# A change to a kernel

A Trainium2 kernel in raw Bass. Each change is traced through the code before it is run; then its result is given, and at the end why.

## The inputs

From the reference program:

~~~python
D_MODEL = 1024
BATCH = 1
SEQ = 1024
DEPTH = 2
DEC_BATCH = 1
DEC_SEQ = 256
PAST_LEN = 128
GRID_W = 64
HD = 64
H_A = 4
Q_LORA = 256
KV_LORA = 128
NOPE_A = 64
ROPE_A = 32
V_A = 64
H_B = 4
DIL_PATTERNS = ((128, 1), (512, 4), (2048, 16))
N_BUCKETS = 32
MAX_DISTANCE = 1024
H_C = 8
KV_C = 2
D_MIX = H_A * V_A + H_B * HD + H_C * HD
IN_SIZES = (Q_LORA, KV_LORA, ROPE_A, H_B * HD, H_B * HD, H_B * HD, H_C * HD, KV_C * HD, KV_C * HD)
N_IN = sum(IN_SIZES)
D_FF = 2816
CONV_W = 3
Q_BLOCK = 128
ROPE_THETA = 10000.0
EPS = 1e-6
kernel_name = 'hybrid_parallel_encoder'
_drawn_inputs = setup_inputs
def setup_inputs(seed: int = 0) -> dict:
    key = jax.random.key(seed)
    ks = jax.random.split(key, 20)
    f32 = jnp.float32
    def nrm(k, shape, scale):
        return jax.random.normal(k, shape, f32) * scale
    def gain(k, shape):
        return 1.0 + 0.05 * jax.random.normal(k, shape, f32)
    return {
        'x_prompt': nrm(ks[0], (BATCH, SEQ, D_MODEL), 1.0),
        'x_sample': nrm(ks[1], (DEC_BATCH, DEC_SEQ, D_MODEL), 1.0),
        'rel_bias': nrm(ks[2], (N_BUCKETS, H_B), 0.5),
        'norm_mix_pre': gain(ks[3], (DEPTH, D_MODEL)),
        'norm_mix_post': gain(ks[4], (DEPTH, D_MODEL)),
        'w_in': nrm(ks[5], (DEPTH, D_MODEL, N_IN), D_MODEL ** -0.5),
        'q_lora_norm': gain(ks[6], (DEPTH, Q_LORA)),
        'w_uq': nrm(ks[7], (DEPTH, Q_LORA, H_A * (NOPE_A + ROPE_A)), Q_LORA ** -0.5),
        'kv_norm': gain(ks[8], (DEPTH, KV_LORA)),
        'w_ukv': nrm(ks[9], (DEPTH, KV_LORA, H_A * (NOPE_A + V_A)), KV_LORA ** -0.5),
        'c_q_norm': gain(ks[10], (DEPTH, HD)),
        'c_k_norm': gain(ks[11], (DEPTH, HD)),
        'w_out': nrm(ks[12], (DEPTH, D_MIX, D_MODEL), D_MIX ** -0.5),
        'norm_ffn_pre': gain(ks[13], (DEPTH, D_MODEL)),
        'norm_ffn_post': gain(ks[14], (DEPTH, D_MODEL)),
        'w_up': nrm(ks[15], (DEPTH, D_MODEL, 2 * D_FF), D_MODEL ** -0.5),
        'conv_w': nrm(ks[16], (DEPTH, CONV_W, 2 * D_FF), CONV_W ** -0.5),
        'conv_b': nrm(ks[17], (DEPTH, 2 * D_FF), 0.01),
        'w_down': nrm(ks[18], (DEPTH, D_FF, D_MODEL), D_FF ** -0.5),
    }
def setup_inputs(seed=0):
    import zlib
    import numpy as np
    out = dict(_drawn_inputs(seed))
    spreads = {}
    factors = {'conv_b': 4.592}
    for name, (base, spread) in spreads.items():
        noise = np.random.default_rng([zlib.crc32(name.encode()), seed]).standard_normal(out[name].shape)
        drawn = base * np.exp(spread * noise) if base else spread * noise
        out[name] = __import__('jax').numpy.asarray(drawn.astype(out[name].dtype))
    for name, factor in factors.items():
        out[name] = (out[name] * factor).astype(out[name].dtype)
    return out
~~~

## The kernel

This version passes the check below. Parts that the changes do not touch are left out, as marked.

~~~python
import math
from contextlib import ExitStack
import numpy as np
import concourse.bass as bass
from concourse import mybir
from concourse.alu_op_type import AluOpType as ALU
F32 = mybir.dt.float32
F32R = mybir.dt.float32r
ACT = mybir.ActivationFunctionType
AX = mybir.AxisListType
P = 128
D = 1024
DEPTH = 2
SEGS = ((0, 1024), (1024, 256))
T = 1280
BLOCKS = ((0, 512), (512, 512), (1024, 256))
KC = D // P
NT = T // P
H_A, H_B, H_C = 4, 4, 8
HEADS = H_A + H_B + H_C
D_FF = 2816
# ... lines 22 to 24 left out
N_DIST = 2048
XO_EARLY = 5
GW = 1920
LOG_SET = "natural_log_exp_and_others"
QAN, QAR, KAN, KAR, VA = 0, 256, 384, 640, 672
QB, KB, VB = 928, 1184, 1440
# ... lines 31 to 36 stand in the diff
    at = [(nc.sbuf_base + 31) // 32 * 32]
    def take(name, shape, dt=F32):
        t = nc.alloc_sbuf_tensor_at(name, shape, dt, offset=at[0])
        at[0] += 4 * int(np.prod(shape[1:]))
        at[0] = (at[0] + 31) // 32 * 32
        return t
    c.ident = take("ident", [P, P])
    c.ident_r = take("ident_r", [P, P], F32R)
    c.ones = take("ones", [P, P])
# ... lines 46 to 53 stand in the diff
    c.hl = take("hl", [P, KC, T], F32R)
    raw_at = at[0]
    c.raw = [take(f"raw{i}", [P, KC, P]) for i in range(2)]
    wh_at = at[0]
    c.wh = [take(f"wh{i}", [P, KC, P], F32R) for i in range(2)]
    c.wl = [take(f"wl{i}", [P, KC, P], F32R) for i in range(2)]
# ... lines 60 to 69 left out
    at[0] = cb_at
# ... lines 71 to 73 left out
    at[0] = wh_at
    c.mlp_sq = [take(f"mlp_sq{i}", [P, 512]) for i in range(2)]
    at[0] = after_y
    c.out_sq = [take(f"out_sq{i}", [P, 512]) for i in range(2)]
    at[0] = after_y
# ... lines 79 to 81 left out
    at[0] = cb_at
    c.tmp = [take(f"tmp{i}", [P, T]) for i in range(3)]
    at[0] = wh_at
    c.xsq = [take(f"xsq{i}", [P, T]) for i in range(2)]
    c.lnt = take("lnt", [P, T])
    assert at[0] <= arena
# ... lines 88 to 95 stand in the diff
    c.line = take("line", [4, N_DIST])
    c.rel = take("rel", [32, H_B])
    at[0] = arena
    c.stage = [take(f"stage{i}", [P, T]) for i in range(3)]
# ... lines 100 to 102 left out
    c.psq = [take(f"psq{i}", [P, T]) for i in range(2)]
# ... lines 104 to 109 left out
    at[0] = after_common
    c.rot = [take(f"rot{i}", [P, T]) for i in range(2)]
    c.st2 = [take(f"st2_{i}", [P, T]) for i in range(2)]
    at[0] = arena
# ... lines 114 to 126 left out
    at[0] = raw_at
# ... lines 128 to 139 left out
def bank(c, b, w=512, rows=slice(0, P), off=0):
    return c.ps[rows, b * 512 + off:b * 512 + off + w]
def end_phase(nc, sems):
    nums = [s.num for s in sems]
    nc.multi_engine_barrier(list(nc.engines), sems_to_clear=range(min(nums), max(nums) + 1))
def product(pe, out, pairs):
    for k, (wh, wl, xh, xl) in enumerate(pairs):
        pe.matmul(out, wh, xh, start=(k == 0), stop=False)
# ... lines 148 to 158 stand in the diff
def build_tables(nc, c):
    with ExitStack() as ex:
        def sem(name):
            return ex.enter_context(nc.semaphore(name))
        loaded, products, added, stored, const = sem("loaded"), sem("products"), sem("added"), sem("stored"), sem("const")
        with nc.Block() as block:
            @block.sync
            def _(sp):
                for dst, src in ((c.onehot[:], c.d_onehot), (c.logc[:], c.d_logc), (c.rel[:], c.rel_bias),
                                 (c.ident[:], c.d_ident), (c.ones[:], c.d_ones), (c.block_ones[:], c.d_block_ones),
                                 (c.perm_c[:], c.d_perm_c), (c.perm_a[:], c.d_perm_a)):
                    sp.dma_start(dst, src).then_inc(loaded, 16)
# ... lines 171 to 179 stand in the diff
                for j in range(4):
                    pe.matmul(bank(c, j, rows=slice(0, H_B)), c.rel[:], c.onehot[:, 512 * j:512 * j + 512],
# ... lines 182 to 191 left out
def roots(act, c, sum_banks, sums_ready, logged, root):
    for b, (t0, w) in enumerate(BLOCKS):
        act.wait_ge(sums_ready, b + 1)
        act.activation(c.lnt[:, t0:t0 + w], bank(c, sum_banks + b, w), ACT.Ln, scale=1.0 / D, bias=c.eps[:]).then_inc(logged, 1)
        act.wait_ge(logged, b + 1)
        act.activation(c.r[:, t0:t0 + w], c.lnt[:, t0:t0 + w], ACT.Exp, scale=-0.5).then_inc(root, 1)
def turn_input(nc, c):
    TB = 5
    with ExitStack() as ex:
        def sem(name):
            return ex.enter_context(nc.semaphore(name))
        arrived = [sem(f"arrived{i}") for i in range(4)]
        turned, copied, stored = sem("turned"), sem("copied"), sem("stored")
        squared, summed, logged, root = sem("squared"), sem("summed"), sem("logged"), sem("root")
        xsq = [t[:, 0:D].rearrange("p (k t) -> p k t", k=KC) for t in c.xsq]
        with nc.Block() as block:
            @block.sync
            def _(sp):
                for t in range(NT):
                    if t >= 4:
# ... lines 212 to 221 stand in the diff
                    b = (0, 0, 0, 0, 1, 1, 1, 1, 2, 2)[t]
                    pe.wait_ge(squared, t + 1)
                    for k in range(KC):
                        last = pe.matmul(bank(c, TB + b, P, off=t * P - BLOCKS[b][0]), c.ones[:], xsq[t % 2][:, k, :],
# ... lines 226 to 261 left out
def turn_output(nc, c):
    with ExitStack() as ex:
        def sem(name):
            return ex.enter_context(nc.semaphore(name))
        stored = [sem(f"stored{i}") for i in range(4)]
        turned, copied = sem("turned"), sem("copied")
        with nc.Block() as block:
# ... lines 269 to 286 left out
            def _(sp):
                for t in range(NT):
                    sp.wait_ge(copied, 2 * t + 2)
                    dst = c.y_prompt[0, t * P:(t + 1) * P, :] if t < 8 else c.y_sample[0, (t - 8) * P:(t - 7) * P, :]
                    sp.dma_start(dst, c.tok[t % 4][:]).then_inc(stored[t % 4], 16)
# ... lines 292 to 331 stand in the diff
    with ExitStack() as ex:
        def sem(name):
            return ex.enter_context(nc.semaphore(name))
        late, summed, logged, root = sem("late"), sem("summed"), sem("logged"), sem("root")
        scaled, added_pool, added_dve = sem("scaled"), sem("added_pool"), sem("added_dve")
        squared, sq_read, new_summed, new_logged, new_root, stored = (sem("squared"), sem("sq_read"), sem("new_summed"),
                                                                      sem("new_logged"), sem("new_root"), sem("stored"))
# ... lines 339 to 343 left out
        with nc.Block() as block:
# ... lines 345 to 391 left out
            def _(pool):
                for k in range(KC):
                    if k not in ON_DVE:
                        pool.wait_ge(scaled, k + 1)
                        if k >= XO_EARLY:
                            pool.wait_ge(late, 16 * (KC - XO_EARLY))
# ... lines 398 to 412 stand in the diff
            @block.scalar
            def _(act):
# ... lines 415 to 425 stand in the diff
                            dve.wait_ge(lo_dve, ON_DVE.index(k - 3) + 1)
                        else:
                            dve.wait_ge(lo_pool, k - 2 - sum(j < k - 3 for j in ON_DVE))
                    dve.scalar_tensor_tensor(out=c.tmp[k % 3][:], in0=c.y[:, k, :], scalar=c.gain[:, gain + k:gain + k + 1],
# ... lines 430 to 455 stand in the diff
    wide = {4: lambda t: t[:].rearrange("p k n -> p (k n)")[:, 0:2 * H_A * HQ],
# ... lines 457 to 459 left out
    with ExitStack() as ex:
        def sem(name):
            return ex.enter_context(nc.semaphore(name))
        raw_arrived = [sem("raw_arrived0"), sem("raw_arrived1")]
        w_hi, w_lo, w_used = sem("w_hi"), sem("w_lo"), sem("w_used")
# ... lines 465 to 468 left out
        stored = [sem(f"stored{i}") for i in range(3)]
        with nc.Block() as block:
            @block.sync
# ... lines 472 to 490 stand in the diff
                sp.dma_start(c.s_z[QAR:QAR + P, :], c.stage[1][:]).then_inc(stored[1], 16)
                for j in range(2, 8):
                    sp.wait_ge(evacuated, 4 + j)
                    row = outs[j - 1][3]
                    sp.dma_start(c.s_z[row:row + P, :], c.stage[j % 3][:]).then_inc(stored[j % 3], 16)
# ... lines 496 to 498 left out
            def _(pe):
                def aux(x, lhs_rhs, rows, w):
# ... lines 501 to 504 left out
                    for k, (lhs, rhs) in enumerate(lhs_rhs):
# ... lines 506 to 520 stand in the diff
                for b, (t0, w) in enumerate(BLOCKS):
                    aux(3 + b, [(c.ones[:], c.psq[0][:, t0:t0 + w])], slice(0, P), w)
                pe.wait_ge(evacuated, 4)
                for b, (t0, w) in enumerate(BLOCKS):
# ... lines 525 to 531 stand in the diff
                    pairs = [tuple(wide[unit](t[unit % 2])[:, i * row_len + col:i * row_len + col + P] for t in (c.wh, c.wl)) + (k,)
                             for i, k in enumerate(chunks)]
                    for b, (t0, w) in enumerate(BLOCKS):
                        last = product(pe, bank(c, 3 * (m % 2) + b, w),
# ... lines 536 to 544 left out
            def _(act):
                act.preload_act_table_set(LOG_SET)
                def sums(x, b, width):
# ... lines 548 to 550 left out
                        act.wait_ge(normed, 2)
# ... lines 552 to 559 stand in the diff
                            sums(b, b, 256)
                    act.wait_ge(w_used, n + 1)
                    if n == 2:
                        act.wait_ge(aux_done, 3)
# ... lines 564 to 574 stand in the diff
# ... lines 575 to 577 left out
                act.activation(c.lath[:, 2, :], c.lat[2][:], ACT.Copy).then_inc(lat_hi, 1)
                for j in range(1, 8):
                    m = 3 + j
                    act.wait_ge(unit_done, j)
# ... lines 582 to 593 stand in the diff
# ... lines 594 to 596 left out
                pool.tensor_tensor(c.psq[1][0:32, :], c.stage[0][0:32, :], c.cos[0:32, :], ALU.mult).then_inc(cos_done, 1)
                pool.wait_ge(lat_hi, 3)
                pool.tensor_tensor(c.latl[:, 2, :], c.lat[2][:], c.lath[:, 2, :].bitcast(F32), ALU.subtract).then_inc(lat_lo, 1)
# ... lines 600 to 605 stand in the diff
                    dve.scalar_tensor_tensor(out=c.lat[i][:], in0=c.lat[i][:], scalar=c.gain[:, gain:gain + 1], in1=c.pr[:],
# ... lines 607 to 628 left out
def head_projections(nc, c, L):
    UNITS = 12
    rows = [QB, QB + P, KB, KB + P, VB, VB + P, QC, QC + P, QC + 2 * P, QC + 3 * P, KC_ROW, VC]
    ROPED = range(6, 11)
    with ExitStack() as ex:
        def sem(name):
            return ex.enter_context(nc.semaphore(name))
        raw_arrived = [sem("raw_arrived0"), sem("raw_arrived1")]
        w_hi, w_lo, w_used = sem("w_hi"), sem("w_lo"), sem("w_used")
        tables, evacuated, squared, unit_sum, turned = sem("tables"), sem("evacuated"), sem("squared"), sem("unit_sum"), sem("turned")
        sum_read, turn_read, root, cos_done, added, roped = (sem("sum_read"), sem("turn_read"), sem("root"), sem("cos_done"),
                                                             sem("added"), sem("roped"))
        stored = [sem(f"stored{i}") for i in range(3)]
        with nc.Block() as block:
            @block.sync
            def _(sp):
                sp.dma_start(c.cos[:], c.d_cos_c).then_inc(tables, 16)
                sp.dma_start(c.sin[:], c.d_sin_c).then_inc(tables, 16)
                def store(n):
                    if n in ROPED:
                        sp.wait_ge(roped, n - 5)
# ... lines 650 to 658 stand in the diff
                    store(n)
                for i in range(3):
# ... lines 661 to 683 stand in the diff
                def roots(n):
                    r = n - 6
                    for b, (t0, w) in enumerate(BLOCKS):
                        x = 3 * r + b
                        act.wait_ge(unit_sum, x + 1)
                        if r >= 1:
                            act.wait_ge(roped, r)
# ... lines 691 to 698 stand in the diff
                        act.wait_ge(stored[n % 3], 16 * (n // 3))
                    if n in ROPED:
                        if n >= 8:
                            act.wait_ge(unit_sum, 3 * (n - 7))
                        act.activation(c.psq[n % 2][:], unit_psum(c, n % 2), ACT.Square).then_inc(squared, 1)
                        g = G_CK if n == 10 else G_CQ
                        act.activation(c.stage[n % 3][:], unit_psum(c, n % 2), ACT.Identity, scale=c.gain[:, g:g + 1]).then_inc(evacuated, 1)
# ... lines 706 to 722 stand in the diff
                            pool.wait_ge(roped, n - 7)
                        pool.tensor_tensor(c.st2[n % 2][:], c.stage[n % 3][:], c.cos[:], ALU.mult).then_inc(cos_done, 1)
# ... lines 725 to 741 left out
def attention(nc, c):
    STEPS = []
    for half in range(2):
# ... lines 745 to 799 left out
        def sem(name):
            return ex.enter_context(nc.semaphore(name))
# ... lines 802 to 808 left out
        scored, exp_done, lo_pool, lo_dve, pv_done = sem("scored"), sem("exp_done"), sem("lo_pool"), sem("lo_dve"), sem("pv_done")
        ln_done, rden_done, scaled, out_hi, out_lo = sem("ln_done"), sem("rden_done"), sem("scaled"), sem("out_hi"), sem("out_lo")
# ... lines 811 to 1131 left out
        def sem(name):
            return ex.enter_context(nc.semaphore(name))
        raw_arrived = [sem("raw_arrived0"), sem("raw_arrived1")]
        w_hi, w_lo, w_used, evacuated = sem("w_hi"), sem("w_lo"), sem("w_used"), sem("evacuated")
# ... lines 1136 to 1182 left out
def gated_mlp(nc, c, L):
    DOWN_BANKS = [3, 4, 5, 6, 7] * 4 + [3, 4, 6, 7]
    def first(i):
        return 4 + 6 * (i - 1)
    with ExitStack() as ex:
        def sem(name):
            return ex.enter_context(nc.semaphore(name))
        raw_arrived = [sem("raw_arrived0"), sem("raw_arrived1")]
        w_hi, w_lo, w_used = sem("w_hi"), sem("w_lo"), sem("w_used")
        centred, shifted, gelu_done, gated, act_hi, act_lo = (sem("centred"), sem("shifted"),
            sem("gelu_done"), sem("gated"), sem("act_hi"), sem("act_lo"))
# ... lines 1194 to 1222 stand in the diff
                sp.wait_ge(act_lo, 2 * FF_PAIRS)
                for k in range(XO_EARLY):
                    sp.dma_start(c.xo[k][:], c.s_x[:, k, :]).then_inc(residual, 16)
# ... lines 1226 to 1240 stand in the diff
                        if u == 0:
                            pe.wait_ge(shifted, 4 * it)
                        elif u == 3 and wait:
# ... lines 1244 to 1246 left out
                        last = product(pe, bank(c, DOWN_BANKS[u], w),
                                       [(c.wh[s][:, o, :], c.wl[s][:, o, :], c.ah[:, k, t0:t0 + w], c.al[:, k, t0:t0 + w])
                                        for k, s in enumerate(slots)])
                        if u == 23:
# ... lines 1251 to 1258 stand in the diff
                up(n, 1, 4, 0)
# ... lines 1260 to 1263 left out
                with pe.Fori(2, FF_PAIRS) as i:
# ... lines 1265 to 1267 left out
                    up(n + 3, 1, 4 * i + 1, 1, downs=i)
                    up(n + 4, 2, 4 * i + 2, 0)
# ... lines 1270 to 1276 stand in the diff
            @block.scalar
            def _(act):
                def centre(i, unit, used):
                    act.wait_ge(w_used, used)
                    j = i * 2 + unit // 2 + (unit % 2) * (D_FF // P)
                    act.activation(c.cb[unit][:], unit_psum(c, unit % 2), ACT.Identity, scale=c.conv[:, 1, bass.ds(j, 1)],
                                   bias=c.conv[:, 3, bass.ds(j, 1)]).then_inc(centred, 1)
                def gelu(i, k):
                    act.wait_ge(shifted, i * 4 + 2 * k + 1)
                    act.activation(c.cb[2 * k][:], c.cb[2 * k][:], ACT.Gelu_apprx_tanh).then_inc(gelu_done, 1)
# ... lines 1287 to 1294 stand in the diff
                gelu(0, 0)
# ... lines 1296 to 1327 left out
                                   ACT.Square).then_inc(squared, 1)
# ... lines 1329 to 1343 stand in the diff
                lo(5, 2, 1)
# ... lines 1345 to 1410 left out
def encoder(nc, c):
    c.s_x = nc.dram_tensor("residual", (P, KC, T), F32, kind="Internal").ap()
    c.s_z = nc.dram_tensor("heads", (Z_ROWS, T), F32, kind="Internal").ap()
    c.s_line = nc.dram_tensor("distance_lines", (H_B, N_DIST), F32, kind="Internal").ap()
# ... lines 1415 to 1430 stand in the diff
def rope_tables(positions, n_freq):
# ... lines 1432 to 1444 left out
    half, exact = 16, 8
# ... lines 1446 to 1470 left out
def kernel(**inputs):
# ... lines 1472 to 1476 left out
    def declare(name, a):
        a = np.ascontiguousarray(a)
        arrays[name] = a
        return nc.dram_tensor(name, a.shape, mybir.dt.from_np(a.dtype), kind="ExternalInput").ap()
    (c.x_prompt, c.x_sample, c.rel_bias, c.norm_mix_pre, c.norm_mix_post, c.w_in, c.q_lora_norm, c.w_uq, c.kv_norm, c.w_ukv,
     c.c_q_norm, c.c_k_norm, c.w_out, c.norm_ffn_pre, c.norm_ffn_post, c.w_up, c.conv_w, c.conv_b, c.w_down) = [
# ... lines 1483 to 1487 left out
    c.y_prompt = nc.dram_tensor("y_prompt", (1, 1024, D), F32, kind="ExternalOutput").ap()
    c.y_sample = nc.dram_tensor("y_sample", (1, 256, D), F32, kind="ExternalOutput").ap()
# ... lines 1490 to 1492 left out
~~~

## The check

Each version is built for the chip and then run in the instruction-level simulator with its race detector on. The run must end, and the outputs must be finite and agree with the reference within bounds. A version can fail by a data race, a semaphore race, a deadlock, NaN or inf, wrong values, a read of memory that it has not written, or a refusal by the build. The simulator fills memory that was never written with NaN and refuses most reads of bytes that still belong to an earlier tile.

## Change 1, to the kernel above

~~~diff
--- before.py
+++ after.py
@@ -31,6 +31,7 @@
 QC, KC_ROW, VC = 1696, 2208, 2336
 Z_ROWS = 2464
 G_MIX_PRE, G_MIX_POST, G_FFN_PRE, G_FFN_POST, G_QL, G_KV, G_CQ, G_CK, N_GAINS = 0, 8, 16, 24, 32, 34, 35, 36, 37
+N_PARAMS = N_GAINS + 4 * (2 * D_FF // P)
 class Ctx:
     pass
 def place_buffers(nc, c):
@@ -46,8 +47,10 @@
     c.block_ones = take("block_ones", [P, P])
     c.perm_c = take("perm_c", [P, P])
     c.perm_a = take("perm_a", [P, P])
-    c.gain = take("gain", [P, N_GAINS])
-    c.conv = take("conv", [P, 4, 2 * D_FF // P])
+    c.params = take("params", [P, N_PARAMS])
+    c.gain = c.params[:, 0:N_GAINS]
+    c.conv = c.params[:, N_GAINS:].rearrange("p (t j) -> p t j", t=4)
+    c.all_params = take("all_params", [P, DEPTH * N_PARAMS])
     c.eps = take("eps", [P, 1])
     h_at = at[0]
     c.hh = take("hh", [P, KC, T], F32R)
@@ -88,8 +91,8 @@
     at[0] = cb_at
     c.tok = [take(f"tok{i}", [P, D]) for i in range(4)]
     at[0] = after_y
-    c.gain_rows = take("gain_rows", [N_GAINS, P])
-    c.conv_rows = take("conv_rows", [2 * D_FF // P, 4, P])
+    c.gain_rows = [take(f"gain_rows{i}", [N_GAINS, P]) for i in range(DEPTH)]
+    c.conv_rows = [take(f"conv_rows{i}", [2 * D_FF // P, 4, P]) for i in range(DEPTH)]
     at[0] = after_y
     c.onehot = take("onehot", [32, N_DIST])
     c.logc = take("logc", [4, N_DIST])
@@ -148,11 +151,13 @@
         pe.matmul(out, wh, xl, start=False, stop=False)
         last = pe.matmul(out, wl, xh, start=False, stop=(k == len(pairs) - 1))
     return last
-def project(pe, c, slot, half):
+def project(pe, c, slot, half, after_block=None):
     for b, (t0, w) in enumerate(BLOCKS):
         last = product(pe, bank(c, 3 * half + b, w),
                        [(c.wh[slot][:, k, :], c.wl[slot][:, k, :], c.hh[:, k, t0:t0 + w], c.hl[:, k, t0:t0 + w])
                         for k in range(KC)])
+        if after_block and b < 2:
+            after_block(b)
     return last
 def unit_psum(c, half, t0=0, t1=T, rows=slice(0, P)):
     return c.ps[rows, half * 1536 + t0:half * 1536 + t1]
@@ -171,9 +176,6 @@
                 sp.wait_ge(added, 4)
                 sp.dma_start(c.s_line, c.line[:]).then_inc(stored, 16)
                 sp.wait_ge(stored, 16)
-                for h in range(H_B):
-                    sp.dma_start(c.s_lines[h], bass.AP(tensor=c.s_line.tensor, offset=h * N_DIST, ap=[[0, P], [1, N_DIST]])).then_inc(stored, 16)
-                sp.wait_ge(stored, 16 * (1 + H_B))
             @block.tensor
             def _(pe):
                 pe.wait_ge(loaded, 16 * 8)
@@ -212,10 +214,12 @@
                         sp.wait_ge(turned, 2 * (t - 3))
                     src = c.x_prompt[0, t * P:(t + 1) * P, :] if t < 8 else c.x_sample[0, (t - 8) * P:(t - 7) * P, :]
                     sp.dma_start(c.tok[t % 4][:], src).then_inc(arrived[t % 4], 16)
+                for h in range(H_B):
+                    sp.dma_start(c.s_lines[h], bass.AP(tensor=c.s_line.tensor, offset=h * N_DIST, ap=[[0, P], [1, N_DIST]])).then_inc(stored, 16)
                 sp.wait_ge(copied, 2 * NT)
                 for k in range(KC // 2):
                     sp.dma_start(c.s_x[:, k, :], c.y[:, k, :]).then_inc(stored, 16)
-                sp.wait_ge(stored, 16 * (KC // 2))
+                sp.wait_ge(stored, 16 * (H_B + KC // 2))
             @block.tensor
             def _(pe):
                 def sums(t):
@@ -292,40 +296,42 @@
                 for i in range(4):
                     sp.wait_ge(stored[i], 16 * ((NT - 1 - i) // 4 + 1))
         end_phase(nc, stored + [turned, copied])
-def load_params(nc, c, L):
+def load_params(nc, c):
+    nj = 2 * D_FF // P
     with ExitStack() as ex:
         def sem(name):
             return ex.enter_context(nc.semaphore(name))
         loaded, turned, copied = sem("loaded"), sem("turned"), sem("copied")
-        nj = 2 * D_FF // P
         with nc.Block() as block:
             @block.sync
             def _(sp):
-                n = 0
-                for ap, row, rows in ((c.norm_mix_pre, G_MIX_PRE, 8), (c.norm_mix_post, G_MIX_POST, 8),
-                                      (c.norm_ffn_pre, G_FFN_PRE, 8), (c.norm_ffn_post, G_FFN_POST, 8),
-                                      (c.q_lora_norm, G_QL, 2), (c.kv_norm, G_KV, 1)):
-                    sp.dma_start(c.gain_rows[row:row + rows, :],
-                                 ap[bass.ds(L, 1), :].rearrange("a (r p) -> (a r) p", p=P)).then_inc(loaded, 16)
-                for ap, row in ((c.c_q_norm, G_CQ), (c.c_k_norm, G_CK)):
-                    for half in range(2):
-                        sp.dma_start(c.gain_rows[row:row + 1, 64 * half:64 * half + 64], ap[bass.ds(L, 1), :]).then_inc(loaded, 16)
-                for t in range(3):
-                    sp.dma_start(c.conv_rows[:, t, :], c.conv_w[bass.ds(L, 1), t, :].rearrange("a (j p) -> (a j) p", p=P)).then_inc(loaded, 16)
-                sp.dma_start(c.conv_rows[:, 3, :], c.conv_b[bass.ds(L, 1), :].rearrange("a (j p) -> (a j) p", p=P)).then_inc(loaded, 16)
+                for i in range(DEPTH):
+                    for ap, row, rows in ((c.norm_mix_pre, G_MIX_PRE, 8), (c.norm_mix_post, G_MIX_POST, 8),
+                                          (c.norm_ffn_pre, G_FFN_PRE, 8), (c.norm_ffn_post, G_FFN_POST, 8),
+                                          (c.q_lora_norm, G_QL, 2), (c.kv_norm, G_KV, 1)):
+                        sp.dma_start(c.gain_rows[i][row:row + rows, :],
+                                     ap[i:i + 1, :].rearrange("a (r p) -> (a r) p", p=P)).then_inc(loaded, 16)
+                    for ap, row in ((c.c_q_norm, G_CQ), (c.c_k_norm, G_CK)):
+                        for half in range(2):
+                            sp.dma_start(c.gain_rows[i][row:row + 1, 64 * half:64 * half + 64], ap[i:i + 1, :]).then_inc(loaded, 16)
+                    sp.dma_start(c.conv_rows[i][:, 0:3, :], c.conv_w[i].rearrange("t (j p) -> j t p", p=P)).then_inc(loaded, 16)
+                    sp.dma_start(c.conv_rows[i][:, 3, :], c.conv_b[i:i + 1, :].rearrange("a (j p) -> (a j) p", p=P)).then_inc(loaded, 16)
             @block.tensor
             def _(pe):
-                pe.wait_ge(loaded, 16 * 14)
-                pe.transpose(bank(c, 0, N_GAINS), c.gain_rows[:], c.ident[0:N_GAINS, 0:N_GAINS]).then_inc(turned, 1)
-                for t in range(4):
-                    last = pe.transpose(bank(c, 1, nj, off=t * nj), c.conv_rows[:, t, :], c.ident[0:nj, 0:nj])
-                last.then_inc(turned, 1)
+                pe.wait_ge(loaded, 16 * 12 * DEPTH)
+                for i in range(DEPTH):
+                    pe.transpose(bank(c, 2 * i, N_GAINS), c.gain_rows[i][:], c.ident[0:N_GAINS, 0:N_GAINS]).then_inc(turned, 1)
+                    for t in range(4):
+                        last = pe.transpose(bank(c, 2 * i + 1, nj, off=t * nj), c.conv_rows[i][:, t, :], c.ident[0:nj, 0:nj])
+                    last.then_inc(turned, 1)
             @block.vector
             def _(dve):
-                dve.wait_ge(turned, 1)
-                dve.tensor_copy(c.gain[:], bank(c, 0, N_GAINS)).then_inc(copied, 1)
-                dve.wait_ge(turned, 2)
-                dve.tensor_copy(c.conv[:], bank(c, 1, 4 * nj).rearrange("p (t j) -> p t j", t=4)).then_inc(copied, 1)
+                for i in range(DEPTH):
+                    at = i * N_PARAMS
+                    dve.wait_ge(turned, 2 * i + 1)
+                    dve.tensor_copy(c.all_params[:, at:at + N_GAINS], bank(c, 2 * i, N_GAINS)).then_inc(copied, 1)
+                    dve.wait_ge(turned, 2 * i + 2)
+                    dve.tensor_copy(c.all_params[:, at + N_GAINS:at + N_PARAMS], bank(c, 2 * i + 1, 4 * nj)).then_inc(copied, 1)
         end_phase(nc, [loaded, turned, copied])
 def add_normed(nc, c, gain):
     ON_DVE = (2, 4, 6)
@@ -398,15 +404,19 @@
                         pool.tensor_tensor(c.y[:, k, :], c.y[:, k, :], c.xo[k][:], ALU.add).then_inc(added_pool, 1)
         end_phase(nc, [late, summed, logged, root, scaled, added_pool, added_dve, squared, sq_read, new_summed, new_logged,
                        new_root, stored])
-def split_normed(nc, c, gain):
+def split_normed(nc, c, L, gain, next_unit):
     ON_DVE = (1, 4, 6)
     with ExitStack() as ex:
         def sem(name):
             return ex.enter_context(nc.semaphore(name))
         scaled, hi_done, lo_pool, lo_dve, stored = sem("scaled"), sem("hi_done"), sem("lo_pool"), sem("lo_dve"), sem("stored")
+        raw_arrived, w_hi, w_lo, unit1_lo = sem("raw_arrived"), sem("w_hi"), sem("w_lo"), sem("unit1_lo")
+        params = sem("params")
         with nc.Block() as block:
             @block.sync
             def _(sp):
+                for i in range(2):
+                    sp.dma_start(c.raw[i][:], next_unit(i)).then_inc(raw_arrived, 16)
                 for k in range(KC // 2, KC):
                     sp.dma_start(c.s_x[:, k, :], c.y[:, k, :]).then_inc(stored, 16)
                 sp.wait_ge(stored, 16 * (KC // 2))
@@ -415,11 +425,17 @@
                 for k in range(KC):
                     act.wait_ge(scaled, k + 1)
                     act.activation(c.hh[:, k, :], c.tmp[k % 3][:], ACT.Copy).then_inc(hi_done, 1)
+                    if k in (4, 5):
+                        act.wait_ge(raw_arrived, 32)
+                        act.activation(c.wh[k - 4][:], c.raw[k - 4][:], ACT.Copy).then_inc(w_hi, 1)
             @block.vector
             def _(dve):
                 def low(k):
                     dve.wait_ge(hi_done, k + 1)
                     dve.tensor_tensor(c.hl[:, k, :], c.tmp[k % 3][:], c.hh[:, k, :].bitcast(F32), ALU.subtract).then_inc(lo_dve, 1)
+                if gain == G_MIX_PRE:
+                    dve.tensor_copy(c.params[:], c.all_params[:, bass.ds(L * N_PARAMS, N_PARAMS)]).then_inc(params, 1)
+                    dve.wait_ge(params, 1)
                 for k in range(KC):
                     if k >= 3:
                         if k - 3 in ON_DVE:
@@ -430,26 +446,35 @@
                                              in1=c.r[:], op0=ALU.mult, op1=ALU.mult).then_inc(scaled, 1)
                     if k - 1 in ON_DVE:
                         low(k - 1)
+                dve.wait_ge(w_hi, 2)
+                dve.tensor_tensor(c.wl[1][:], c.raw[1][:], c.wh[1][:].bitcast(F32), ALU.subtract).then_inc(unit1_lo, 1)
             @block.gpsimd
             def _(pool):
                 for k in range(KC):
                     if k not in ON_DVE:
                         pool.wait_ge(hi_done, k + 1)
                         pool.tensor_tensor(c.hl[:, k, :], c.tmp[k % 3][:], c.hh[:, k, :].bitcast(F32), ALU.subtract).then_inc(lo_pool, 1)
-        end_phase(nc, [scaled, hi_done, lo_pool, lo_dve, stored])
+                pool.wait_ge(w_hi, 1)
+                pool.tensor_tensor(c.wl[0][:], c.raw[0][:], c.wh[0][:].bitcast(F32), ALU.subtract).then_inc(w_lo, 1)
+        end_phase(nc, [scaled, hi_done, lo_pool, lo_dve, stored, raw_arrived, w_hi, w_lo, unit1_lo, params])
 def w_in_chunk(c, L, col):
     return c.w_in[bass.ds(L, 1), :, col:col + P].rearrange("a (k p) n -> p (a k) n", p=P)
-def load_weights(sp, c, n, dst, src, raw_arrived, w_lo):
-    if n >= 2:
-        sp.wait_ge(w_lo, n - 1)
+def head_unit(c, L, n):
+    return w_in_chunk(c, L, 416 + P * n if n < 6 else 1184 + P * (n - 6))
+def up_unit(c, L, i, unit):
+    col = (i * 2 + unit // 2) * P + (unit % 2) * D_FF
+    return c.w_up[bass.ds(L, 1), :, bass.ds(col, P)].rearrange("a (k p) n -> p (a k) n", p=P)
+def load_weights(sp, c, n, dst, src, raw_arrived, w_lo, ready=0):
+    if n >= 2 + ready:
+        sp.wait_ge(w_lo, n - 1 - ready)
     sp.dma_start(dst, src).then_inc(raw_arrived[n % 2], 16)
-def split_hi(act, c, n, raw_arrived, w_used, w_hi, part=lambda t: t[:], arrivals=None):
-    act.wait_ge(raw_arrived[n % 2], 16 * (arrivals or n // 2 + 1))
+def split_hi(act, c, n, raw_arrived, w_used, w_hi, part=lambda t: t[:], arrivals=None, ready=0):
+    act.wait_ge(raw_arrived[n % 2], 16 * ((arrivals or n // 2 + 1) - ready // 2))
     if n >= 2:
         act.wait_ge(w_used, n - 1)
     act.activation(part(c.wh[n % 2]), part(c.raw[n % 2]), ACT.Copy).then_inc(w_hi, 1)
-def split_lo(pool, c, n, w_hi, w_lo, part=lambda t: t[:]):
-    pool.wait_ge(w_hi, n + 1)
+def split_lo(pool, c, n, w_hi, w_lo, part=lambda t: t[:], ready=0):
+    pool.wait_ge(w_hi, n + 1 - ready)
     pool.tensor_tensor(part(c.wl[n % 2]), part(c.raw[n % 2]), part(c.wh[n % 2]).bitcast(F32), ALU.subtract).then_inc(w_lo, 1)
 def latent_projections(nc, c, L):
     HQ, HV = 96, 128
@@ -472,19 +497,22 @@
             def _(sp):
                 sp.dma_start(c.cos[:], c.d_cos_a).then_inc(tables, 16)
                 sp.dma_start(c.sin[:], c.d_sin_a).then_inc(tables, 16)
-                for n in range(4):
-                    load_weights(sp, c, n, c.raw[n % 2][:], w_in_chunk(c, L, P * n), raw_arrived, w_lo)
-                sp.wait_ge(w_lo, 3)
+                for n in (2, 3):
+                    load_weights(sp, c, n, c.raw[n % 2][:], w_in_chunk(c, L, P * n), raw_arrived, w_lo, 2)
+                sp.wait_ge(w_lo, 1)
                 for k in range(2):
                     src = c.w_uq[bass.ds(L, 1), k * P:k * P + P, :].rearrange("a p (h n) -> (a p) h n", h=H_A)
                     dst = wide[4](c.raw[0]).rearrange("p (k n) -> p k n", k=2)[:, k, :]
                     sp.dma_start(dst[:, 0:P].rearrange("p (h n) -> p h n", h=H_A), src[:, :, 64:96]).then_inc(raw_arrived[0], 16)
                     sp.dma_start(dst[:, P:3 * P].rearrange("p (h n) -> p h n", h=H_A), src[:, :, 0:64]).then_inc(raw_arrived[0], 16)
-                sp.wait_ge(w_lo, 4)
+                sp.wait_ge(w_lo, 2)
                 src = c.w_ukv[bass.ds(L, 1), :, :].rearrange("a p (h n) -> (a p) h n", h=H_A)
                 for part in range(2):
                     dst = wide[5](c.raw[1])[:, 256 * part:256 * part + 256].rearrange("p (h n) -> p h n", h=H_A)
                     sp.dma_start(dst, src[:, :, 64 * part:64 * part + 64]).then_inc(raw_arrived[1], 16)
+                for i in range(2):
+                    sp.wait_ge(w_lo, 3 + i)
+                    sp.dma_start(c.raw[i][:], head_unit(c, L, i)).then_inc(raw_arrived[i], 16)
                 sp.wait_ge(roped, 1)
                 sp.dma_start(c.s_z[KAR:KAR + 32, :], c.stage[0][0:32, :]).then_inc(stored[0], 16)
                 sp.wait_ge(roped, 2)
@@ -506,15 +534,15 @@
                         last = pe.matmul(bank(c, 6 + x % 2, w, rows), lhs, rhs, start=(k == 0), stop=(k == len(lhs_rhs) - 1))
                     last.then_inc(aux_done, 1)
                 for n in range(3):
-                    pe.wait_ge(w_lo, n + 1)
                     if n >= 2:
+                        pe.wait_ge(w_lo, n - 1)
                         pe.wait_ge(evacuated, n - 1)
                     last = project(pe, c, n % 2, n % 2)
                     last.then_inc(w_used, 1)
                 pe.wait_ge(squared, 2)
                 for b, (t0, w) in enumerate(BLOCKS):
                     aux(b, [(c.ones[:], c.psq[i][:, t0:t0 + w]) for i in range(2)], slice(0, P), w)
-                pe.wait_ge(w_lo, 4)
+                pe.wait_ge(w_lo, 2)
                 pe.wait_ge(evacuated, 2)
                 project(pe, c, 1, 1).then_inc(w_used, 1)
                 pe.wait_ge(squared, 3)
@@ -525,7 +553,7 @@
                     aux(6 + b, [(c.perm_a[0:32, 0:32], c.stage[0][0:32, t0:t0 + w])], slice(0, 32), w)
                 for j, (unit, col, chunks, row) in enumerate(outs):
                     m = 4 + j
-                    pe.wait_ge(w_lo, unit + 1)
+                    pe.wait_ge(w_lo, unit - 1)
                     pe.wait_ge(lat_lo, 1 + max(chunks))
                     pe.wait_ge(evacuated, m - 1)
                     row_len = H_A * (HQ if unit == 4 else HV)
@@ -552,8 +580,6 @@
                     act.activation(c.pln[:, t0:t0 + w], bank(c, 6 + x % 2, w), ACT.Ln, scale=1.0 / width, bias=c.eps[:]).then_inc(aux_read_act, 1)
                     act.wait_ge(aux_read_act, x + 1)
                     act.activation(c.pr[:, t0:t0 + w], c.pln[:, t0:t0 + w], ACT.Exp, scale=-0.5).then_inc(root, 1)
-                split_hi(act, c, 0, raw_arrived, w_used, w_hi)
-                split_hi(act, c, 1, raw_arrived, w_used, w_hi)
                 for n in range(3):
                     if n == 2:
                         for b in range(3):
@@ -564,11 +590,11 @@
                     act.activation(c.psq[n % 2][:], unit_psum(c, n % 2), ACT.Square).then_inc(squared, 1)
                     act.activation(c.lat[n][:], unit_psum(c, n % 2), ACT.Copy).then_inc(evacuated, 1)
                     if n < 2:
-                        split_hi(act, c, n + 2, raw_arrived, w_used, w_hi)
-                split_hi(act, c, 4, raw_arrived, w_used, w_hi, wide[4], 6)
+                        split_hi(act, c, n + 2, raw_arrived, w_used, w_hi, ready=2)
+                split_hi(act, c, 4, raw_arrived, w_used, w_hi, wide[4], 6, 2)
                 act.wait_ge(w_used, 4)
                 act.activation(c.stage[0][0:32, :], unit_psum(c, 1, rows=slice(0, 32)), ACT.Copy).then_inc(evacuated, 1)
-                split_hi(act, c, 5, raw_arrived, w_used, w_hi, wide[5], 4)
+                split_hi(act, c, 5, raw_arrived, w_used, w_hi, wide[5], 4, 2)
                 for i in range(2):
                     act.wait_ge(normed, i + 1)
                     act.activation(c.lath[:, i, :], c.lat[i][:], ACT.Copy).then_inc(lat_hi, 1)
@@ -582,12 +608,16 @@
                     if j >= 3:
                         act.wait_ge(stored[j % 3], 16 * (j // 3))
                     act.activation(c.stage[j % 3][:], unit_psum(c, m % 2), ACT.Copy).then_inc(evacuated, 1)
+                    if j in (3, 7):
+                        i = j // 4
+                        act.wait_ge(raw_arrived[i], 16 * (6, 4)[i])
+                        act.activation(c.wh[i][:], c.raw[i][:], ACT.Copy).then_inc(w_hi, 1)
             @block.gpsimd
             def _(pool):
-                for n in range(4):
-                    split_lo(pool, c, n, w_hi, w_lo)
-                split_lo(pool, c, 4, w_hi, w_lo, wide[4])
-                split_lo(pool, c, 5, w_hi, w_lo, wide[5])
+                for n in (2, 3):
+                    split_lo(pool, c, n, w_hi, w_lo, ready=2)
+                split_lo(pool, c, 4, w_hi, w_lo, wide[4], 2)
+                split_lo(pool, c, 5, w_hi, w_lo, wide[5], 2)
                 for i in range(2):
                     pool.wait_ge(lat_hi, i + 1)
                     pool.tensor_tensor(c.latl[:, i, :], c.lat[i][:], c.lath[:, i, :].bitcast(F32), ALU.subtract).then_inc(lat_lo, 1)
@@ -600,6 +630,9 @@
                 pool.wait_ge(evacuated, 5)
                 pool.wait_ge(roped, 1)
                 pool.tensor_tensor(c.psq[1][:], c.stage[1][:], c.cos[:], ALU.mult).then_inc(cos_done, 1)
+                for i in range(2):
+                    pool.wait_ge(w_hi, 5 + i)
+                    pool.tensor_tensor(c.wl[i][:], c.raw[i][:], c.wh[i][:].bitcast(F32), ALU.subtract).then_inc(w_lo, 1)
             @block.vector
             def _(dve):
                 def scale_latent(i, gain):
@@ -650,9 +683,8 @@
                     else:
                         sp.wait_ge(evacuated, n + 1)
                     sp.dma_start(c.s_z[rows[n]:rows[n] + P, :], c.stage[n % 3][:]).then_inc(stored[n % 3], 16)
-                for n in range(UNITS):
-                    col = 416 + P * n if n < 6 else 1184 + P * (n - 6)
-                    load_weights(sp, c, n, c.raw[n % 2][:], w_in_chunk(c, L, col), raw_arrived, w_lo)
+                for n in range(2, UNITS):
+                    load_weights(sp, c, n, c.raw[n % 2][:], head_unit(c, L, n), raw_arrived, w_lo, 2)
                     if n >= 4:
                         store(n - 4)
                 for n in range(UNITS - 4, UNITS):
@@ -661,23 +693,25 @@
                     sp.wait_ge(stored[i], 16 * 4)
             @block.tensor
             def _(pe):
-                def norm_and_turn(n):
+                def norm_and_turn(n, b):
                     r = n - 6
+                    t0, w = BLOCKS[b]
                     pe.wait_ge(evacuated, n + 1)
-                    for b, (t0, w) in enumerate(BLOCKS):
-                        if 3 * r + b >= 1:
-                            pe.wait_ge(sum_read, 3 * r + b)
-                        pe.matmul(bank(c, 6, w), c.block_ones[:], c.psq[n % 2][:, t0:t0 + w], start=True, stop=True).then_inc(unit_sum, 1)
-                        if 3 * r + b >= 1:
-                            pe.wait_ge(turn_read, 3 * r + b)
-                        pe.matmul(bank(c, 7, w), c.perm_c[:], c.stage[n % 3][:, t0:t0 + w], start=True, stop=True).then_inc(turned, 1)
+                    if 3 * r + b >= 1:
+                        pe.wait_ge(sum_read, 3 * r + b)
+                    pe.matmul(bank(c, 6, w), c.block_ones[:], c.psq[n % 2][:, t0:t0 + w], start=True, stop=True).then_inc(unit_sum, 1)
+                    if 3 * r + b >= 1:
+                        pe.wait_ge(turn_read, 3 * r + b)
+                    pe.matmul(bank(c, 7, w), c.perm_c[:], c.stage[n % 3][:, t0:t0 + w], start=True, stop=True).then_inc(turned, 1)
                 for n in range(UNITS):
-                    pe.wait_ge(w_lo, n + 1)
                     if n >= 2:
+                        pe.wait_ge(w_lo, n - 1)
                         pe.wait_ge(evacuated, n - 1)
-                    project(pe, c, n % 2, n % 2).then_inc(w_used, 1)
                     if n - 1 in ROPED:
-                        norm_and_turn(n - 1)
+                        project(pe, c, n % 2, n % 2, lambda b: norm_and_turn(n - 1, b)).then_inc(w_used, 1)
+                        norm_and_turn(n - 1, 2)
+                    else:
+                        project(pe, c, n % 2, n % 2).then_inc(w_used, 1)
             @block.scalar
             def _(act):
                 act.preload_act_table_set(LOG_SET)
@@ -691,8 +725,6 @@
                         act.activation(c.pln[:, t0:t0 + w], bank(c, 6, w), ACT.Ln, scale=1.0 / 64, bias=c.eps[:]).then_inc(sum_read, 1)
                         act.wait_ge(sum_read, x + 1)
                         act.activation(c.pr[:, t0:t0 + w], c.pln[:, t0:t0 + w], ACT.Exp, scale=-0.5).then_inc(root, 1)
-                split_hi(act, c, 0, raw_arrived, w_used, w_hi)
-                split_hi(act, c, 1, raw_arrived, w_used, w_hi)
                 for n in range(UNITS):
                     act.wait_ge(w_used, n + 1)
                     if n >= 3:
@@ -706,17 +738,15 @@
                     else:
                         act.activation(c.stage[n % 3][:], unit_psum(c, n % 2), ACT.Copy, scale=0.125 if n < 2 else 1.0).then_inc(evacuated, 1)
                     if n + 2 < UNITS:
-                        split_hi(act, c, n + 2, raw_arrived, w_used, w_hi)
+                        split_hi(act, c, n + 2, raw_arrived, w_used, w_hi, ready=2)
                     if n - 1 in ROPED:
                         roots(n - 1)
             @block.gpsimd
             def _(pool):
-                split_lo(pool, c, 0, w_hi, w_lo)
-                split_lo(pool, c, 1, w_hi, w_lo)
                 pool.wait_ge(tables, 32)
                 for n in range(UNITS):
                     if n + 2 < UNITS:
-                        split_lo(pool, c, n + 2, w_hi, w_lo)
+                        split_lo(pool, c, n + 2, w_hi, w_lo, ready=2)
                     if n in ROPED:
                         pool.wait_ge(evacuated, n + 1)
                         if n >= 8:
@@ -1194,29 +1224,25 @@
         down_done, down_added, cleared, left = sem("down_done"), sem("down_added"), sem("cleared"), sem("left")
         squared, summed, residual = sem("squared"), sem("summed"), sem("residual")
         with nc.Block() as block:
-            def up_src(i, unit):
-                col = (i * 2 + unit // 2) * P + (unit % 2) * D_FF
-                return c.w_up[bass.ds(L, 1), :, bass.ds(col, P)].rearrange("a (k p) n -> p (a k) n", p=P)
             def down_src(i, k):
                 return c.w_down[bass.ds(L, 1), bass.ds((i * 2 + k) * P, P), :].rearrange("a p n -> p (a n)")
             @block.sync
             def _(sp):
-                def load(n, parity, src, flat=False):
-                    sp.wait_ge(w_lo, n - 1)
+                def load(n, parity, src, flat=False, wait=True):
+                    if wait:
+                        sp.wait_ge(w_lo, n - 3)
                     dst = c.raw[parity][:].rearrange("p k n -> p (k n)") if flat else c.raw[parity][:]
                     sp.dma_start(dst, src).then_inc(raw_arrived[parity], 16)
-                sp.dma_start(c.raw[0][:], up_src(0, 0)).then_inc(raw_arrived[0], 16)
-                sp.dma_start(c.raw[1][:], up_src(0, 1)).then_inc(raw_arrived[1], 16)
-                load(2, 0, up_src(0, 2))
-                load(3, 1, up_src(0, 3))
+                load(2, 0, up_unit(c, L, 0, 2), wait=False)
+                load(3, 1, up_unit(c, L, 0, 3), wait=False)
                 with sp.Fori(1, FF_PAIRS) as i:
                     n = first(i)
-                    load(n, 0, up_src(i, 0))
+                    load(n, 0, up_unit(c, L, i, 0))
                     load(n + 1, 1, down_src(i - 1, 0), True)
                     load(n + 2, 0, down_src(i - 1, 1), True)
-                    load(n + 3, 1, up_src(i, 1))
-                    load(n + 4, 0, up_src(i, 2))
-                    load(n + 5, 1, up_src(i, 3))
+                    load(n + 3, 1, up_unit(c, L, i, 1))
+                    load(n + 4, 0, up_unit(c, L, i, 2))
+                    load(n + 5, 1, up_unit(c, L, i, 3))
                 n = first(FF_PAIRS)
                 load(n, 0, down_src(FF_PAIRS - 1, 0), True)
                 load(n + 1, 1, down_src(FF_PAIRS - 1, 1), True)
@@ -1226,15 +1252,16 @@
                 sp.wait_ge(residual, 16 * XO_EARLY)
             @block.tensor
             def _(pe):
-                def up(n, slot, m, half, wait=True, downs=None):
-                    pe.wait_ge(w_lo, n + 1)
+                def up(n, slot, m, half, wait=True, downs=None, ready=True):
+                    if ready:
+                        pe.wait_ge(w_lo, n - 1)
                     if downs is not None:
                         pe.wait_ge(down_added, downs * 24 - 2)
                     if wait:
                         pe.wait_ge(shifted, m - 1)
                     project(pe, c, slot, half).then_inc(w_used, 1)
                 def down(n, slots, it, wait=True):
-                    pe.wait_ge(w_lo, n + 2)
+                    pe.wait_ge(w_lo, n)
                     pe.wait_ge(act_lo, it * 2)
                     for u in range(24):
                         o, (t0, w) = u // 3, BLOCKS[u % 3]
@@ -1251,8 +1278,8 @@
                             last.then_inc(w_used, 2)
                         else:
                             last.then_inc(down_done, 1)
-                up(0, 0, 0, 0, False)
-                up(1, 1, 1, 1, False)
+                up(0, 0, 0, 0, False, ready=False)
+                up(1, 1, 1, 1, False, ready=False)
                 up(2, 2, 2, 0)
                 up(3, 0, 3, 1)
                 n = first(1)
@@ -1270,7 +1297,7 @@
                     up(n + 5, 0, 4 * i + 3, 1)
                 down(first(FF_PAIRS), (1, 2), FF_PAIRS)
             def split(act, n, slot, parity, raws, wait=True):
-                act.wait_ge(raw_arrived[parity], 16 * raws)
+                act.wait_ge(raw_arrived[parity], 16 * (raws - 1))
                 if wait:
                     act.wait_ge(w_used, n - 2)
                 act.activation(c.wh[slot][:], c.raw[parity][:], ACT.Copy).then_inc(w_hi, 1)
@@ -1287,8 +1314,6 @@
                 def hi(i, k):
                     act.wait_ge(gated, i * 2 + k + 1)
                     act.activation(c.ah[:, k, :], c.cb[2 * k][:], ACT.Copy).then_inc(act_hi, 1)
-                split(act, 0, 0, 0, 1, False)
-                split(act, 1, 1, 1, 1, False)
                 split(act, 2, 2, 0, 2, False)
                 centre(0, 0, 1)
                 split(act, 3, 0, 1, 2)
@@ -1329,15 +1354,13 @@
             @block.gpsimd
             def _(pool):
                 def lo(n, slot, parity):
-                    pool.wait_ge(w_hi, n + 1)
+                    pool.wait_ge(w_hi, n - 1)
                     pool.tensor_tensor(c.wl[slot][:], c.raw[parity][:], c.wh[slot][:].bitcast(F32), ALU.subtract).then_inc(w_lo, 1)
                 def act_low(i, k):
                     pool.wait_ge(act_hi, i * 2 + k + 1)
                     pool.tensor_tensor(c.al[:, k, :], c.cb[2 * k][:], c.ah[:, k, :].bitcast(F32), ALU.subtract).then_inc(act_lo, 1)
-                lo(0, 0, 0)
-                lo(1, 1, 1)
+                lo(2, 2, 0)
                 pool.memset(c.y[:], 0.0).then_inc(cleared, 1)
-                lo(2, 2, 0)
                 lo(3, 0, 1)
                 lo(4, 1, 0)
                 act_low(0, 0)
@@ -1415,16 +1438,16 @@
     c.s_lines = nc.dram_tensor("distance_tables", (H_B, P, N_DIST), F32, kind="Internal").ap()
     place_buffers(nc, c)
     build_tables(nc, c)
+    load_params(nc, c)
     turn_input(nc, c)
     with nc.Fori(0, DEPTH) as L:
-        load_params(nc, c, L)
-        split_normed(nc, c, G_MIX_PRE)
+        split_normed(nc, c, L, G_MIX_PRE, lambda i: w_in_chunk(c, L, P * i))
         latent_projections(nc, c, L)
         head_projections(nc, c, L)
         attention(nc, c)
         output_projection(nc, c, L)
         add_normed(nc, c, G_MIX_POST)
-        split_normed(nc, c, G_FFN_PRE)
+        split_normed(nc, c, L, G_FFN_PRE, lambda i: up_unit(c, L, 0, i))
         gated_mlp(nc, c, L)
         add_normed(nc, c, G_FFN_POST)
     turn_output(nc, c)
~~~

### Trace

1. The hunks in order:
- `N_PARAMS`, `place_buffers`: `params`, with `gain` and `conv` as views, plus `all_params`; two `gain_rows` and two `conv_rows`.
- `project`: gains `after_block`, called after blocks 0 and 1.
- `build_tables` / `turn_input`: the four `s_lines` copies move, with `stored`.
- `load_params`: both layers at once, banks 0 to 3.
- `split_normed`: loads `raw`, splits units 0 and 1 into `wh`/`wl`, copies `params`.
- `load_weights`, `split_hi`, `split_lo`: a `ready` offset.
- `latent_projections`: starts at unit 2, prefetches two head units.
- `head_projections`: starts at unit 2; `norm_and_turn` runs per block inside `project`.
- `gated_mlp`: counts shifted by 2. `encoder`: new call order.

2. Parameters. `N_PARAMS` = 37 + 4*44 = 213. Growth is about 1.7 KB per partition; the total cannot be formed from the printed lines. The row buffers take 2*512 + 2*2048 = 5120 bytes at `after_y`, less than `onehot` alone (8192) at the same place. DMAs per layer: 6 + 4 + 1 + 1 = 12, and PE waits `16 * 12 * DEPTH`. Does DVE read a bank PE is writing? Layer 0 uses banks 0 and 1, layer 1 uses 2 and 3, and each copy waits for its own `turned` count 1 to 4. Closed by `dve.wait_ge(turned, 2 * i + 2)`.

3. Lines tables. `s_line` is complete at `sp.wait_ge(stored, 16)` in the previous phase. In `turn_input` there are 4 + 4 DMAs on `stored`, and the wait is `16 * (H_B + KC // 2)` = 128. Closed.

4. `split_normed`. Both raw loads count on `raw_arrived`, and ACT waits for the full 32 before either split. Pool waits `w_hi` 1 and DVE waits `w_hi` 2 before reading raw and wh. The parameter copy writes `params`, which the same engine then reads as a scalar. The Trainium skill's VectorE page says the automatic DRAIN does not make a same-engine read after write safe and that a semaphore removes the stale read, and `dve.wait_ge(params, 1)` supplies one. The dynamic read covers 0:213 or 213:426 of 426 columns. Whether `c.r` overlaps `raw` rests on lines left out.

5. `latent_projections`, `raw_arrived[0]`: unit 2 gives 16, four `w_uq` DMAs give 80, head unit 0 gives 96. The waits are 16*(2-1) = 16, 16*(6-1) = 80 and 16*6 = 96. `raw_arrived[1]`: 16, then 48, then 64; the waits are 16, 16*(4-1) = 48 and 64. They agree. `w_lo`: units 2, 3, 4, 5 give 1 to 4, and PE waits `unit - 1` = 3 or 4. SP reloads raw[0] at `w_lo` 3, after unit 4 is split.

6. Is wh[0] overwritten while unit 4 is still in use? ACT splits head unit 0 at j = 3, after `act.wait_ge(unit_done, j)` with 3. Row sizes suggest three unit 4 outputs (one QAR, two QAN); the `outs` list is left out. At j = 7 all seven outputs are done. Pool's `w_hi` 5 and 6 follow four earlier increments. SP issues the head loads before its roped stores, but they need only `w_lo` 3 and 4, which come from ACT splits placed before any `stored` wait. No cycle here.

7. `head_projections`, weights. Load n = 4 waits `w_lo` 1, which is unit 2. `split_hi` for n = 2 waits 16 and for n = 4 waits 32, matching arrivals. PE at n = 2 waits `w_lo` 1. The counts agree up to n = 11: PE waits 10, and ten units are split in this phase.

8. `head_projections`, sums. For n - 1 in `ROPED` PE runs:
`project(pe, c, n % 2, n % 2, lambda b: norm_and_turn(n - 1, b)).then_inc(w_used, 1)`.
The increment of `w_used` sits on the last matmul of block 2, so it comes after both callbacks. Could a callback need something ACT does only after that increment?

First such trip, n = 7:
- Projects 0 to 6 have given `w_used` = 7.
- After block 0, `norm_and_turn(6, 0)`: r = 0, `pe.wait_ge(evacuated, 7)`. ACT gives this in its iteration 6 after `w_used` 7. 3*r + b = 0, so there is no `sum_read` wait. The sum matmul makes `unit_sum` 1 and the turn matmul makes `turned` 1.
- After block 1, `norm_and_turn(6, 1)`: 3*r + b = 1, so `pe.wait_ge(sum_read, 1)`.

9. Who raises `sum_read`? In `roots`, `...ACT.Ln, scale=1.0 / 64, bias=c.eps[:]).then_inc(sum_read, 1)` on ACT. `roots(n - 1)` is called at the end of ACT's iteration n under `if n - 1 in ROPED`. In iteration 6 the test is on 5, outside range(6, 11), so nothing is called. `roots(6)` belongs to iteration 7, whose first line is `act.wait_ge(w_used, n + 1)`, that is 8.
- `w_used` 8 is the increment of project 7.
- PE has not issued block 2 of project 7: it stands at `sum_read` >= 1.
- ACT stands at `w_used` >= 8.

10. Does anything break the cycle? `w_used` has no other source in this phase: the PE loop increments it once per unit, on the return of `project`. `sum_read` is raised only in `roots`. Each engine runs its stream in order, and the later `roots(6)` sits behind ACT's wait. The semaphores cannot carry values from earlier, since the passing version relied on these same counts from zero. In the old code `w_used` was raised before `norm_and_turn(n - 1)` began, so ACT could enter iteration 7 and read each sum. The order of the two is now reversed. The cycle closes on every schedule.

11. `gated_mlp`: `load` waits n - 3, `up` waits n - 1, `down` waits n, `lo` waits `w_hi` n - 1 and `split` waits raws - 1. All are shifted by the two units already split. For n = 4: `w_lo` 1 is unit 2, which frees raw[0]. The counts are consistent. `lo(2, 2, 0)` before the memset adds no dependence on it.

12. Weighing: the earlier phases trace clean in their printed lines. In layer 0, at unit 7 of `head_projections`, PE waits for `sum_read` 1 inside project 7 while ACT waits for `w_used` 8, which that same project must deliver. The forecast is a deadlock, certain on every schedule.

Verdict before the run: it deadlocks (chance of passing: 3 in 100).

### Result

The version deadlocked.

~~~text
DeadlockException: Deadlock detected!
simulate(): machine quiescent with 45 timeline(s) still parked — deadlock:
  core 0 I-1518: parked on SemWait { wait: SyncWait { sync_type: semaphore, id: 165, ant_name: Some("roped"), wait_mode: sem_ge_imm, wait_value: Some(1), wait_reg: None }, receive_overhead_ns: 0 }
  core 0 I-2109: parked on SemWait { wait: SyncWait { sync_type: semaphore, id: 160, ant_name: Some("sum_read"), wait_mode: sem_ge_imm, wait_value: Some(1), wait_reg: None }, receive_overhead_ns: 29 }
~~~

## Trying a fix

Steps 8 to 10 found this. I-2109 is PE's `sum_read` wait for 1 inside project 7; I-1518, `roped` for 1, is likely SP's `store(6)`, stuck downstream. ACT must run `roots(n - 1)` before waiting for `w_used`; moving that call keeps the interleaving.

~~~diff
--- before.py
+++ after.py
@@ -727,4 +727,6 @@
                         act.activation(c.pr[:, t0:t0 + w], c.pln[:, t0:t0 + w], ACT.Exp, scale=-0.5).then_inc(root, 1)
                 for n in range(UNITS):
+                    if n - 1 in ROPED:
+                        roots(n - 1)
                     act.wait_ge(w_used, n + 1)
                     if n >= 3:
@@ -740,6 +742,4 @@
                     if n + 2 < UNITS:
                         split_hi(act, c, n + 2, raw_arrived, w_used, w_hi, ready=2)
-                    if n - 1 in ROPED:
-                        roots(n - 1)
             @block.gpsimd
             def _(pool):
~~~

ACT now serves block 0's sum while PE is inside project 7, so `sum_read` reaches 1 and block 2 can issue. The third sum follows project 7 without needing ACT's next evacuation. Unit n + 1 was split in iteration n - 1, before these roots, so PE's weights do not depend on them. Counts and space stay unchanged. The remaining risk is DVE's left-out order or a later fault that the deadlock hid; a pass is likely. Chance of passing: 84 in 100.

The patched version passed the check.

The run confirms that the moved roots break the cycle; DVE's side, left out, was guessed, and no chip ran it. The patch cures the fault and keeps the interleaving, with more order than needed: by the printed lines only block 0's root has to come before ACT's wait for `w_used`. ACT's evacuation of unit n now follows all three. "PE's weights do not depend on them" fails for unit n + 2, whose `split_hi` follows those roots. No other printed call passes a callback to `project`.

## Why change 1 failed

The rule comes from the code: a wait inside a unit may not depend on work queued behind that unit's own completion. In the starting kernel the whole project, with its increment, came before `norm_and_turn`. A chip would hang too (not run): the Trainium skill's page on hangs names unsatisfiable semaphore waits as a cause.

The trace in hindsight. The forecast was right, and steps 8 and 9 decided it. Step 3 places the `s_line` wait in the previous phase, but `load_params` now runs between `build_tables` and `turn_input`; the wait still comes earlier, so its conclusion holds. Step 6 rested on a guess at the `outs` list ("Row sizes suggest"), and step 4 left the overlap of `c.r` with `raw` open. Step 10 argued from the passing version that semaphores start at zero; `end_phase` with `sems_to_clear` is the direct evidence. The patched version's pass settles, for the simulator, the doubts in steps 2, 4 and 6, since its repair touches only ACT's order in `head_projections`.

To carry over. When waits are moved inside a group of instructions whose last one carries the completion increment, check that each awaited semaphore is raised by work its engine can reach before waiting for that same completion.
